# Transformer block: two FFNs, mLSTM and attention mixer, modulated residuals

A Trainium2 kernel in raw Bass, and a series of changes to it. Each change is traced through the code, then its result is given.

The kernel keeps 640 tokens in SBUF as eight 128-row chunks `x[:, k, :]` and runs a feed-forward part, a mixer and a second feed-forward part, each between `normed` and `residual`. Weight tiles are split into a high part by the scalar engine and a low part by the vector engine; the tensor engine multiplies them, and tile `t` leaves its result in the two PSUM banks of `both(t.slot)`. The mixer runs 20 mLSTM units through `spread_m`, `front_of`, `decays`, `nums_of`, `outputs` and `turn_hm`, then 80 attention units through `scores`, `top`, the scalar engine's `Exp`, `divide`, `turn_p` and `values`. Attention units alternate between two sets of buffers and banks by parity; mLSTM units do so in buffers such as `sa` and `hmt` and in banks 0 to 3, and share banks 4 to 7. Every order between engines comes from counting semaphores that an instruction increments when it completes.

## The inputs

The reference program's inputs, by name, type and shape:

~~~text
x_prompt: float32 [1, 128, 1024]
x_sample: float32 [1, 512, 1024]
c: float32 [1, 1024]
cache_k: float32 [1, 1, 128, 4, 64]
cache_v: float32 [1, 1, 128, 4, 64]
state_C: float32 [1, 1, 2, 8, 64, 128]
state_n: float32 [1, 1, 2, 8, 64]
state_m: float32 [1, 1, 2, 8]
c_ctx: float32 [1024]
w_mod: float32 [1, 1024, 9216]
b_mod: float32 [1, 9216]
norm_pre: float32 [1, 3, 1024]
norm_post: float32 [1, 3, 1024]
ffn_w_in: float32 [1, 2, 1024, 5632]
ffn_w_out: float32 [1, 2, 2816, 1024]
w_in_mix: float32 [1, 1024, 6688]
mlstm_gate_bias: float32 [1, 2, 2, 8]
mlstm_norm: float32 [1, 1024]
qk_norm: float32 [1, 2, 64]
w_branch_m: float32 [1, 1024, 1024]
w_branch_a: float32 [1, 1024, 1024]
w_out: float32 [1, 1024, 1024]
~~~

## The kernel

This version passes the check below. Parts that the changes do not touch are left out, as marked.

~~~python
from contextlib import ExitStack
import numpy as np
import concourse.bass as bass
from concourse import mybir
F32 = mybir.dt.float32
F32R = mybir.dt.float32r
ALU = mybir.AluOpType
ACT = mybir.ActivationFunctionType
AX = mybir.AxisListType
P = 128
D = 1024
KC = D // P
TP, TS = 128, 512
N = TP + TS
LAG = 3
BANK_A = 2
LN_EXP = "natural_log_exp_and_others"
NT = N // P
HALF = N // 2
DFF = 2816
NJ = DFF // P
PHASES = (8, 8, 6)
PAST = 128
H, DK, DV = 8, 64, 128
AH, KVH, HD = 16, 4, 64
GRID_W = 64
EPS = 1e-6
NMOD = 9
MOD_T = 4
MOD_W = MOD_T * P
MOD_FIRST = 2 * KC // MOD_T
MOD_LATER = NMOD * KC // MOD_T - MOD_FIRST
MOD_DVE = 2
MOD_K = ((0, 3), (3, 6), (6, 8))
RAWS = 4
GROUPS = ((0, slice(0, TP)), (1, slice(TP, N)))
L_GATE, L_MQ, L_MK, L_MV, L_AV, L_AK, L_AQ, L_MO, L_BM, L_BA, L_OUT, L_END = np.cumsum(
    [0, 1, 4, 4, 8, 2, 2, 8, 8, 16, 16, 8]).tolist()
FFN_TILES = 2 * NJ + KC * len(PHASES)
T_MIX = FFN_TILES
T_FFN1 = T_MIX + L_END
T_END = T_FFN1 + FFN_TILES
ROW_M, ROW_END = 2 + 2 * NT + 4 + 7, 2 + 2 * NT + 4 + 7 + 4 + 3
QK = L_MO - L_AK
NKC = L_AQ - L_AK
UNITS = NT * 4
HEADS = NT * AH
STATES = ((0, 0), (1, 0), (0, 1), (1, 4), (0, 2), (1, 3), (0, 3), (1, 2))
C_N = 6 * P + 2 * TS
R_N = H * P + 4 * P + P
V_PRE, V_POST, V_MN, V_CC, V_QG, V_KG, V_N = 72, 96, 120, 128, 144, 145, 146
class Tile:
    def __init__(self, c, i=0):
        self.c, self.i = c, i
        self.raw, self.slot = c % RAWS, c % 2
        self.n = 4 * i + c
        self.quad = i + c // 4
        self.pair = 2 * i + c // 2
    def plus(self, k):
        return Tile(self.c + k, self.i)
def build(nc, a):
    ctx = ExitStack()
    with ctx:
        def sem(name):
            return ctx.enter_context(nc.semaphore(name))
        def at(name, shape, dt, offset):
            return nc.alloc_sbuf_tensor_at(name, shape, dt, offset=offset)
        row = N * 4
        cur = [-(-nc.sbuf_base // 64) * 64]
        def place(name, shape, dt=F32):
            t = at(name, shape, dt, cur[0])
            cur[0] += -(-int(np.prod(shape[1:])) * 4 // 32) * 32
            return t
        cst = place("cst", [P, C_N])
        rowc = place("rowc", [H, R_N])
# ... lines 76 to 85 left out
        h_at = cur[0]
        h_hi = place("h_hi", [P, KC, N], F32R)
        h_lo = place("h_lo", [P, KC, N], F32R)
        raw = [place(f"raw{s}", [P, KC, P]) for s in range(RAWS)]
# ... lines 90 to 92 left out
        sb_at = cur[0]
        sb = [place(f"sb{s}", [P, N]) for s in range(2)]
        sq_at = cur[0]
        sq = [place(f"sq{s}", [P, N]) for s in range(2)]
# ... lines 97 to 109 left out
        vrow2 = at("vrow2", [V_N - P, P], F32, r1 + MOD_FIRST * KC * MOD_W * 4 + 512)
        otok = [at(f"otok{s}", [P, D], F32, r2 + s * D * 4) for s in range(NT)]
        mkt = at("mkt", [P, NT, H * DK], F32, x_at)
        nm = at("nm", [H, 2, N], F32, x_at + 10240)
# ... lines 114 to 157 left out
        psum = ctx.enter_context(nc.psum_tensor("psum", [P, 8, 512], F32))
        def half_out(slot, h):
            return psum[:, 2 * slot + h, 0:HALF]
        def qk(n):
            return ak[:, n, :] if n < NKC else aq[:, n - NKC, :]
        def both(slot):
            return psum[:, 2 * slot:2 * slot + 2, 0:HALF]
        def flat(slot):
            return psum[:, 2 * slot:2 * slot + 2, :].rearrange("p b n -> p (b n)")
        def halves(t):
            return t.rearrange("p (h n) -> p h n", h=2)
        def mod_out(n, bank=7):
            return psum[:, bank, n:n + P]
        ld_small, ld_row, ld_x = sem("ld_small"), sem("ld_row"), [sem(f"ld_x{c}") for c in range(NT)]
        raw_in = [sem(f"raw_in{s}") for s in range(RAWS)]
# ... lines 173 to 178 left out
        mod0_mul, mod0_ev = sem("mod0_mul"), sem("mod0_ev")
        mod_mul, mod_done, mod_ev = sem("mod_mul"), sem("mod_done"), sem("mod_ev")
        mod_ready = sem("mod_ready")
        vec_t, v_ready, silc_ready = sem("vec_t"), sem("v_ready"), sem("silc_ready")
        post_ready, y_in = sem("post_ready"), sem("y_in")
        ysq_in, sq_sum, ystat_mm = sem("ysq_in"), sem("sq_sum"), sem("ystat_mm")
        x_t, x_ev = sem("x_t"), [sem("x_ev0"), sem("x_ev1")]
        sq_in, stat_mm = sem("sq_in"), sem("stat_mm")
        rb_ln, rb_ready = sem("rb_ln"), sem("rb_ready")
        pre_t, pre_h, pre_hi, h_rdy = sem("pre_t"), sem("pre_h"), sem("pre_hi"), sem("h_rdy")
        post_t, x_upd = sem("post_t"), sem("x_upd")
        g_hi_s, g_lo_s = sem("g_hi_s"), sem("g_lo_s")
        x_spill, x_back = sem("x_spill"), sem("x_back")
        tr_done, tr_ev = sem("tr_done"), sem("tr_ev")
        row_d, row_a, tok_t, tok_ev = sem("row_d"), sem("row_a"), sem("tok_t"), sem("tok_ev")
        st_in, kw_in, kv_done, st_upd = sem("st_in"), sem("kw_in"), sem("kv_done"), sem("st_upd")
        m_spread = sem("m_spread")
        front, e_min, e_exp, qw_in, s_in = (sem(n) for n in ("front", "e_min", "e_exp", "qw_in", "s_in"))
        nums, den_s, hm_in, ss_in, hm_sc, hm_t, hm_ev = (
# ... lines 198 to 202 left out
        ck_in, ck_t, ck_ev = sem("ck_in"), sem("ck_t"), sem("ck_ev")
        sc, nmx, aexp, rcp, p_nrm, atr, pta, ptb, pv, ha_ev = (sem(n) for n in (
            "sc", "nmx", "aexp", "rcp", "p_nrm", "atr", "pta", "ptb", "pv", "ha_ev"))
        mg, mg_hi, mg_lo = sem("mg"), sem("mg_hi"), sem("mg_lo")
        hah, hal, yh, yl = sem("hah"), sem("hal"), sem("yh"), sem("yl")
        ot, oe, out_st, misc_st = sem("ot"), [sem("oe0"), sem("oe1")], sem("out_st"), sem("misc_st")
        block = ctx.enter_context(nc.Block())
        @block.sync
        def _(sp):
# ... lines 212 to 214 left out
            def load_mod(n, part):
                lo, hi = MOD_K[part]
                if not (isinstance(n, int) and n == 0):
                    sp.wait_ge(mod_mul, 2 * (KC * (n - 1) + hi))
                src = pick(a["w_mod"][:, :, lo * MOD_W:hi * MOD_W], MOD_FIRST + n)
                sp.dma_start(mw[:, lo:hi, :].rearrange("p k c -> p (k c)"), src).then_inc(mod_in[part], 16)
            def pick(tiles, n):
                if isinstance(n, int):
                    return tiles[n]
                return tiles[bass.ds(n, 1)].rearrange("o p c -> p (o c)")
            sp.dma_start(vrow[:, :], a["vec_rows"][0:P]).then_inc(ld_small, 16)
            sp.dma_start(vrow2[:, :], a["vec_rows"][P:V_N]).then_inc(ld_small, 16)
# ... lines 227 to 237 left out
            def ffn(f, base):
                it = 0
                j0 = 0
                for p, nj in enumerate(PHASES):
                    def ahead(n, u):
                        if u == 0 and not (isinstance(n, int) and n in (0, MOD_LATER - 2)):
                            load_mod(n - 1, 2)
                        elif u >= 2:
# ... lines 246 to 322 left out
            for c in range(NT):
                sp.wait_ge(oe[c % 2], c // 2 + 1)
                dst = a["o_yp"][0] if c == 0 else a["o_ys"][0, (c - 1) * P:c * P]
                sp.dma_start(dst, otok[c][:, :]).then_inc(out_st, 16)
            sp.wait_ge(out_st, 16 * NT)
        @block.tensor
        def _(pe):
# ... lines 330 to 407 left out
            def ffn(f, base):
                it, j0 = 0, 0
                for p, nj in enumerate(PHASES):
                    def tiles_in(i, lo=0):
                        for u in range(lo, 4):
                            project(Tile(base + u, i), KC, h_hi, h_lo)
                        if f == 0 and p < 2:
                            sum_mod(it + i)
                    if p == 0:
                        project_two(Tile(base), Tile(base + 1), h_rdy, 16 * f)
                        tiles_in(0, 2)
                        with pe.Fori(0, nj // 2 - 1) as i:
                            tiles_in(i + 1)
                    else:
                        with pe.Fori(0, nj // 2) as i:
                            tiles_in(i)
                    if p < 2:
                        it += nj // 2
                    base += 2 * nj
                    with pe.Fori(0, 2) as i:
                        for u in range(4):
                            project(Tile(base + u, i), nj, g_hi, g_lo, g_lo_s if u == 0 else None, NJ * f + j0)
                        if f == 0:
                            sum_mod(it + i)
                    it += 2
                    base += KC
                    j0 += nj
# ... lines 435 to 443 left out
            stats(1)
            def gemm(l, hi=h_hi, lo=h_lo, ready=None, first=0):
                project(Tile(T_MIX + l), KC, hi, lo, ready, first)
            def turn(jb):
# ... lines 448 to 479 left out
            for s, (d, c) in enumerate(STATES):
# ... lines 481 to 490 left out
                last.then_inc(kv_done, 1)
            def spread_m(n):
                c, j = n // 4, n % 4
                tok = slice(c * P, (c + 1) * P)
                if n == 0:
                    pe.wait_ge(tok_ev, 2)
                else:
                    pe.wait_ge(e_min, n)
                bc = psum[:, 4, :].rearrange("p (d g t) -> p d g t", d=2, g=2)
                for hh in range(2):
                    last = mm(bc[:, :, hh, :], sel1[:, 2 * j + hh, :], nm[:, :, tok], start=True, stop=True)
                last.then_inc(m_spread, 1)
            def front_of(n):
                c, j = n // 4, n % 4
                tok = slice(c * P, (c + 1) * P)
                if n >= 1:
                    pe.wait_ge(s_in, n)
                if c > 0:
                    mm(psum[:, 5, P:3 * P].rearrange("p (d t) -> p d t", d=2), sel2[:, j, :], t1[:, :, tok],
                       start=True, stop=True)
                for hh in range(2):
                    half = slice(hh * DK, (hh + 1) * DK)
                    last = mm(psum[:, 5 + hh, 0:P], mk[half, j, tok], mq[half, j, tok], start=True, stop=True)
                last.then_inc(front, 1)
            def nums_of(n):
                c, j = n // 4, n % 4
                pe.wait_ge(s_in, n + 1)
                if n >= 2:
                    pe.wait_ge(hm_in, n - 1)
                else:
                    pe.wait_ge(st_upd, len(STATES))
                for hh in range(2):
                    half = slice(hh * DK, (hh + 1) * DK)
                    for d in range(2):
                        out = psum[:, 2 * (n % 2) + hh, d * (DV + 1):(d + 1) * (DV + 1)]
                        last = mm(out, sa[n % 2][:, (2 * d + hh) * P:(2 * d + hh + 1) * P], vt[:, c, 2 * j + hh, :],
                                  start=True, stop=(c == 0))
                        if c > 0:
                            last = mm(out, qw[half, n % 2, d, :], cs[half, d, c - 1, j, :], start=False, stop=True)
                last.then_inc(nums, 1)
            def turn_hm(n):
                pe.wait_ge(hm_sc, n + 1)
                if n >= 1:
                    pe.wait_ge(hm_ev, n)
                for hh in range(2):
                    last = tp(psum[:, 7, hh * P:(hh + 1) * P], hmt[:, n % 2, hh, :], ident)
                last.then_inc(hm_t, 1)
            spread_m(0)
            front_of(0)
            for n in range(UNITS):
                if n + 1 < UNITS:
                    spread_m(n + 1)
                    front_of(n + 1)
                nums_of(n)
                if n >= 2:
                    turn_hm(n - 2)
            pe.wait_ge(hm_in, UNITS)
            gemm(L_AV)
            turn_hm(UNITS - 2)
            turn_hm(UNITS - 1)
            def qk_stats(n):
                t = Tile(T_MIX + L_AK + n)
                pe.wait_ge(ev[t.slot], t.pair + 1)
                if n >= 1:
                    pe.wait_ge(qk_rb, n)
                    pe.wait_ge(rope, n)
                for h in range(2):
                    mm(half_out(2, h), ones_h, sq[n % 2][:, h * HALF:(h + 1) * HALF], start=True, stop=True)
                mm(psum[:, 6, :], swap, qk(n)[:, TP:N], start=True, stop=True).then_inc(qk_st, 1)
            for l in range(L_AV, L_MO):
                if l > L_AV:
                    gemm(l)
                if l in (L_AV + 1, L_AV + 2):
                    turn(12 + l - 1 - L_AV)
# ... lines 565 to 571 left out
                    pe.wait_ge(rope_out, NKC)
                    pe.wait_ge(ck_ev, 1)
                    for n in range(NKC):
                        last = tp(psum[:, 7, n * P:(n + 1) * P], ak[:, n, 0:P], ident)
                    last.then_inc(ck_t, 1)
                if l > L_AK:
                    qk_stats(l - 1 - L_AK)
            qk_stats(QK - 1)
            def scores(k):
                c, m, s = k // AH, k % AH // 2, k % 2
                half = slice(s * HD, (s + 1) * HD)
                if k >= 2:
                    pe.wait_ge(aexp, k - 1)
                else:
                    pe.wait_ge(ck_ev, 2)
                    pe.wait_ge(ak_sw, 32)
                    pe.wait_ge(rope_out, QK)
                q = aq[half, m, c * P:(c + 1) * P]
                g = m // 2
                key = g // 2 + (0 if g % 2 == s else NKC)
                if c == 0:
                    last = mm(psum[:, 4 * s, 0:P], q, ak[half, key, 0:TP], start=True, stop=True)
                else:
                    mm(psum[:, 4 * s, :], q, ak[half, key, TP:N], start=True, stop=True)
                    last = mm(psum[:, 4 * s + 1, 0:PAST], q, akc[half, m // 2, :], start=True, stop=True)
                last.then_inc(sc, 1)
            def turn_p(k):
                c, s = k // AH, k % 2
                pe.wait_ge(p_nrm, k + 1)
                if k >= 2:
                    pe.wait_ge(ha_ev, k - 1)
                for b in range(1 if c == 0 else NT):
                    bank, o = (4 * s + 2, b) if b < BANK_A else (4 * s + 3, b - BANK_A)
                    last = tp(psum[:, bank, o * P:(o + 1) * P], sa[s][:, b * P:(b + 1) * P], ident)
                last.then_inc(atr, 1)
            def values(k):
                c, m, s = k // AH, k % AH // 2, k % 2
                pe.wait_ge(pta, k + 1)
                if c > 0:
                    pe.wait_ge(ptb, k + 1 - AH)
                tiles = [0] if c == 0 else list(range(1, NT + 1))
                for b, v in enumerate(tiles):
                    last = mm(psum[s * HD:(s + 1) * HD, 4 * s + 3, 3 * P:4 * P],
                              av[:, v, (m // 2) * HD:(m // 2 + 1) * HD], sb[s][:, b * P:(b + 1) * P],
                              start=(b == 0), stop=(b == len(tiles) - 1))
                last.then_inc(pv, 1)
            scores(0)
            for k in range(HEADS):
                if k + 1 < HEADS:
                    scores(k + 1)
                if k >= 1:
                    values(k - 1)
                turn_p(k)
            values(HEADS - 1)
            for l in range(L_MO, L_BM):
                if l == L_MO:
                    pe.wait_ge(ha_ev, HEADS)
                gemm(l)
            for m in range(KC):
                gemm(L_BM + 2 * m)
                gemm(L_BM + 2 * m + 1, m_hi, m_lo, mg_lo if m == 0 else None)
            for m in range(KC):
                gemm(L_BA + 2 * m)
                gemm(L_BA + 2 * m + 1, m_hi, m_lo, hal if m == 0 else None)
            for m in range(KC):
                gemm(L_OUT + m, h_hi, h_lo, yl if m == 0 else None)
            stats_y(1)
            stats(2)
            ffn(1, T_FFN1)
            stats_y(2)
            for k in range(KC):
                pe.wait_ge(x_upd, 2 * KC + k + 1)
                for c in range(NT - 1):
                    last = tp(flat(c)[:, k * P:(k + 1) * P], x[:, k, c * P:(c + 1) * P], ident)
            last.then_inc(ot, 1)
            pe.wait_ge(oe[0], 1)
            for k in range(KC):
                last = tp(flat(0)[:, k * P:(k + 1) * P], x[:, k, (NT - 1) * P:N], ident)
            last.then_inc(ot, 1)
        @block.scalar
        def _(act):
            fn, copy = act.activation, act.copy
            def split(t):
                act.wait_ge(raw_in[t.raw], 16 * (t.quad + 1))
                act.wait_ge(tile_done, t.n + 1)
                copy(whi[t.slot][:, :, :], raw[t.raw][:, :, :]).then_inc(w_hi, 1)
            def done(t):
                act.wait_ge(tile_done, t.n + 3)
# ... lines 660 to 685 left out
            def normed(l):
                for k in range(KC):
                    act.wait_ge(pre_t, 8 * l + k + 1)
                    if k >= 2:
                        act.wait_ge(h_rdy, 8 * l + k - 1)
                    for g, cols in GROUPS:
                        last = fn(sb[k % 2][:, cols], sa[k % 2][:, cols], ACT.Identity,
                                  bias=mod[:, 3 * l * KC + k, g:g + 1], scale=pre_s[:, l, k, g:g + 1])
                    last.then_inc(pre_h, 1)
                    act.wait_ge(pre_h, 8 * l + k + 1)
                    copy(h_hi[:, k, :], sb[k % 2][:, :]).then_inc(pre_hi, 1)
            act.wait_ge(v_ready, 1)
            fn(silc[:, :, :], vT[:, V_CC:V_QG].rearrange("p (g k) -> p g k", g=2), ACT.Silu).then_inc(silc_ready, 1)
            for k in range(0, KC, 2):
                act.wait_ge(x_t, k + 1)
                copy(x[:, k, :], flat(0)[:, 0:N]).then_inc(x_ev[0], 1)
            act.wait_ge(eps_in, 2)
            act.preload_act_table_set(LN_EXP)
            stats(0, lambda k: act.wait_ge(x_ev[k % 2], k // 2 + 1))
            split(Tile(0))
# ... lines 706 to 708 left out
            def ffn(f, base):
                j0 = 0
                for p, nj in enumerate(PHASES):
                    with act.Fori(0, nj // 2) as i:
                        for u in range(4):
                            t = Tile(base + u, i)
                            s = t.c // 2 % 2
                            if u % 2 == 0:
                                done(t)
                                fn(halves(sa[s][:, :]), both(t.slot), ACT.Silu).then_inc(ev[t.slot], 1)
                                split(t.plus(2))
                            else:
                                split(t.plus(2))
                                act.wait_ge(ev[t.slot], t.pair + 1)
                                out = g_hi[:, bass.ds(2 * i + u // 2, 1), :].rearrange("p o n -> p (o n)")
                                copy(out, sb[s][:, :]).then_inc(g_hi_s, 1)
                    base += 2 * nj
                    tail = f == 1 and p == len(PHASES) - 1
                    def outs(t, m):
                        done(t)
                        if p == 0:
                            dst = y[:, bass.ds(m, 1), :].rearrange("p o (h n) -> p (o h) n", h=2)
                            copy(dst, both(t.slot)).then_inc(ev[t.slot], 1)
                    if p == len(PHASES) - 1:
                        act.preload_act_table_set(LN_EXP)
                        act.wait_ge(post_ready, 2 * f + 1)
                        for u in range(KC):
                            if u == KC - 1:
                                square_y(2 * f, u, Tile(base + u))
                            if not (tail and u >= KC - 2):
                                split(Tile(base + u + 2))
                            if u < KC - 1:
                                square_y(2 * f, u, Tile(base + u))
                    else:
                        with act.Fori(0, 2) as i:
                            for u in range(4):
                                t = Tile(base + u, i)
                                outs(t, 4 * i + u)
                                split(t.plus(2))
                    base += KC
                    j0 += nj
# ... lines 750 to 811 left out
            def inv_rms(e):
                act.wait_ge(qk_st, e + 1)
                if e >= 1:
                    act.wait_ge(rope_out, e)
                fn(halves(rb[:, :]), both(2), ACT.Ln, bias=epsc[:, 0:1]).then_inc(qk_rb, 1)
                act.wait_ge(qk_rb, e + 1)
                fn(rb[:, :], rb[:, :], ACT.Exp, scale=-0.5).then_inc(qk_rs, 1)
            for l in range(L_AV, L_MO):
                t = Tile(T_MIX + l)
                done(t)
# ... lines 822 to 827 left out
                    if n >= 2:
                        act.wait_ge(qk_st, n - 1)
                    last = fn(halves(sq[n % 2][:, :]), both(t.slot), ACT.Square)
                last.then_inc(ev[t.slot], 1)
                split(t.plus(2))
                if l > L_AK:
                    inv_rms(l - 1 - L_AK)
            inv_rms(QK - 1)
            def take_p(k):
                c, s = k // AH, k % 2
                act.wait_ge(atr, k + 1)
                if k >= 2:
                    act.wait_ge(pv, k - 1)
                w = P if c == 0 else BANK_A * P
                copy(sb[s][:, 0:w], psum[:, 4 * s + 2, 0:w]).then_inc(pta, 1)
            def store_ha(k):
                c, m, s = k // AH, k % AH // 2, k % 2
                half = slice(s * HD, (s + 1) * HD)
                act.wait_ge(pv, k + 1)
                copy(ha[half, m, c * P:(c + 1) * P], psum[half, 4 * s + 3, 3 * P:4 * P]).then_inc(ha_ev, 1)
            for k in range(HEADS):
                c, s = k // AH, k % 2
                act.wait_ge(nmx, 2 * k + 2)
                if k >= 2:
                    act.wait_ge(atr, k - 1)
                w = P if c == 0 else N
                fn(sa[s][:, 0:w], flat(2 * s)[:, 0:w], ACT.Exp, bias=amax[:, s:s + 1], scale=HD ** -0.5,
                   accum_out=asum[:, s:s + 1]).then_inc(aexp, 1)
                if k >= 1:
                    take_p(k - 1)
                if k >= 2:
                    store_ha(k - 2)
            take_p(HEADS - 1)
            store_ha(HEADS - 2)
            store_ha(HEADS - 1)
            def high(k, dst, src, ready, count, out):
                act.wait_ge(ready, count)
                copy(dst[:, k, :], src).then_inc(out, 1)
            for l in range(L_MO, L_END):
                t = Tile(T_MIX + l)
                done(t)
                if l < L_BM:
                    m = l - L_MO
                    if m >= 2:
                        act.wait_ge(mg, m - 1)
                    fn(halves(sa[m % 2][:, :]), both(t.slot), ACT.Sigmoid).then_inc(ev[t.slot], 1)
                elif l < L_OUT:
                    m, gate = (l - L_BM) % 16 // 2, (l - L_BM) % 2 == 0
                    if gate:
                        if m >= 2:
# ... lines 878 to 880 left out
                else:
                    m = l - L_OUT
                    act.wait_ge(yl, m + 1)
                    copy(halves(y[:, m, :]), both(t.slot)).then_inc(ev[t.slot], 1)
                if l == L_END - 1:
                    square_y(1, m, t)
                split(t.plus(2))
                if L_OUT <= l < L_END - 1:
                    act.wait_ge(post_ready, 2)
                    square_y(1, m, t)
                if L_MO < l <= L_BM:
                    m = l - 1 - L_MO
                    high(m, m_hi, sb[m % 2][:, :], mg, m + 1, mg_hi)
                if l == L_BA - 1:
                    for k in range(KC):
                        high(k, m_hi, ha[:, k, :], ha_ev, HEADS, hah)
                if l == L_OUT - 2:
                    act.preload_act_table_set(LN_EXP)
                    for k in range(KC - 1):
                        high(k, h_hi, y[:, k, :], y_sum, k + 1, yh)
                if l == L_OUT - 1:
                    high(KC - 1, h_hi, y[:, KC - 1, :], y_sum, KC, yh)
            root_y(1)
            stats(2, lambda k: act.wait_ge(x_upd, KC + k + 1))
# ... lines 905 to 907 left out
            for c in range(0, NT, 2):
                act.wait_ge(ot, c // (NT - 1) + 1)
                copy(otok[c][:, :], flat(c % (NT - 1))).then_inc(oe[0], 1)
        @block.vector
        def _(dve):
# ... lines 913 to 918 left out
            def split(t):
                dve.wait_ge(w_hi, t.n + 1)
                tt(wlo[t.slot][:, :, :], raw[t.raw][:, :, :], whi[t.slot][:, :, :].bitcast(F32),
                   ALU.subtract).then_inc(raw_free, 1)
            def done(t):
                dve.wait_ge(tile_done, t.n + 3)
            def inverse(n):
                dve.wait_ge(rb_ready, n + 1)
            def normed(l):
                def low(k):
                    dve.wait_ge(pre_hi, 8 * l + k + 1)
                    tt(h_lo[:, k, :], sb[k % 2][:, :], h_hi[:, k, :].bitcast(F32), ALU.subtract).then_inc(h_rdy, 1)
                for k in range(KC):
                    if k >= 2:
                        dve.wait_ge(pre_h, 8 * l + k - 1)
                    tt(sa[k % 2][:, :], x[:, k, :], rb[:, :], ALU.mult).then_inc(pre_t, 1)
                    if k >= 1:
                        low(k - 1)
                low(KC - 1)
            def add_square(l, m):
                dve.wait_ge(ysq_in, KC * l + m + 1)
                if m == 1:
                    tt(rb[:, :], sq[0][:, :], sq[1][:, :], ALU.add).then_inc(sq_sum, 1)
                elif m >= 2:
                    dve.wait_ge(sq_sum, (KC - 2) * l + m - 1)
                    tt(rb[:, :], rb[:, :], sq[m % 2][:, :], ALU.add).then_inc(sq_sum, 1)
            def residual(l):
                def add(k):
                    dve.wait_ge(post_t, 8 * l + k + 1)
                    tt(x[:, k, :], x[:, k, :], sa[k % 2][:, :], ALU.add).then_inc(x_upd, 1)
                for k in range(KC):
                    if k >= 2:
                        dve.wait_ge(x_upd, 8 * l + k - 1)
                    dve.wait_ge(y_in, KC * l + k + 1)
                    tt(sa[k % 2][:, :], y[:, k, :], rb[:, :], ALU.mult).then_inc(post_t, 1)
                    if k >= 1:
                        add(k - 1)
                add(KC - 1)
            def per_group(col):
                return vT[:, col:col + KC].rearrange("p (k o) -> p k o", o=1).broadcast_to([P, KC, 2])
            def scales(l, which):
                if which == "pre":
# ... lines 961 to 990 left out
            for k in range(1, KC, 2):
                dve.wait_ge(x_t, k + 1)
                copy(x[:, k, :], flat(1)[:, 0:N]).then_inc(x_ev[1], 1)
            dve.wait_ge(v_ready, 1)
            dve.wait_ge(silc_ready, 1)
# ... lines 996 to 1011 left out
            def ffn(f, base):
                it = j0 = 0
                for p, nj in enumerate(PHASES):
                    with dve.Fori(0, nj // 2) as i:
                        for u in range(4):
# ... lines 1017 to 1019 left out
                            if u % 2:
                                g = t.plus(-1)
                                done(t)
                                dve.wait_ge(ev[g.slot], g.pair + 1)
                                tt(halves(sb[s][:, :]), halves(sa[s][:, :]), both(t.slot), ALU.mult).then_inc(ev[t.slot], 1)
                            if f == 0 and p < 2 and u < 3:
                                multiply(it + i, u)
# ... lines 1027 to 1089 left out
            def take_turned(jb):
# ... lines 1091 to 1095 left out
                else:
                    dst = av[:, 0:NT, (jb - 12) * P:(jb - 11) * P]
                copy(dst, flat(2 + jb % 2)[:, 0:N].rearrange("p (c t) -> p c t", c=NT)).then_inc(tr_ev, 1)
            rows = [0]
            def row_step(ins, wait=True):
# ... lines 1101 to 1187 left out
            def decays(n):
                c, j = n // 4, n % 4
                dve.wait_ge(m_spread, n + 1)
                if n >= 2:
                    dve.wait_ge(nums, n - 1)
                e = sa[n % 2][:, 0:4 * P].rearrange("p (d g t) -> p d g t", d=2, g=2)
                for d in range(2):
                    for hh in range(2):
                        o = (2 * d + hh) * P
                        last = stt(e[:, d, hh, :], psum[:, 4, o:o + P], tk[:, 0, c, d, 2 * j + hh:2 * j + hh + 1],
                                   mask[d], ALU.add, ALU.min)
                last.then_inc(e_min, 1)
                dve.wait_ge(front, n + 1)
                if c > 0:
                    q = mq[:, j, c * P:(c + 1) * P].rearrange("p (o t) -> p o t", o=1).broadcast_to([P, 2, P])
                    tt(qw[:, n % 2, :, :], q, psum[:, 5, P:3 * P].rearrange("p (d t) -> p d t", d=2), ALU.mult)
                if n >= 2:
                    scale_hm(n - 2)
                dve.wait_ge(e_exp, n + 1)
                for hh in range(2):
                    s = psum[:, 5 + hh, 0:P].rearrange("p (o t) -> p o t", o=1).broadcast_to([P, 2, P])
                    last = tt(e[:, :, hh, :], e[:, :, hh, :], s, ALU.mult)
                last.then_inc(s_in, 1)
            def outputs(n):
                c, j, s = n // 4, n % 4, n % 2
                dve.wait_ge(nums, n + 1)
                v = psum[:, 2 * s:2 * s + 2, 0:2 * (DV + 1)].rearrange("p g (d v) -> p g d v", d=2)
                dv_, num = v[:, :, :, DV:DV + 1].rearrange("p g d o -> p g (d o)"), v[:, :, :, 0:DV]
                floor = tk[:, 2, c, :, 2 * j:2 * j + 2].rearrange("p d g -> p g d")
                stt(den[:, :, :], dv_, -1.0, floor, ALU.mult, ALU.max).then_inc(den_s, 1)
                dve.wait_ge(den_s, 4 * n + 1)
                tt(den[:, :, :], den[:, :, :], dv_, ALU.max).then_inc(den_s, 1)
                dve.wait_ge(den_s, 4 * n + 2)
                dve.reciprocal(den[:, :, :], den[:, :, :]).then_inc(den_s, 1)
                dve.wait_ge(den_s, 4 * n + 3)
                tmp = sb[0][:, 0:4 * P].rearrange("p (g d v) -> p g d v", g=2, d=2)
                for hh in range(2):
                    r = den[:, hh, :].rearrange("p (d o) -> p d o", o=1).broadcast_to([P, 2, DV])
                    last = tt(tmp[:, hh, :, :], num[:, hh, :, :], r, ALU.mult)
                last.then_inc(den_s, 1)
                dve.wait_ge(den_s, 4 * n + 4)
                if n >= 2:
                    dve.wait_ge(hm_t, n - 1)
                tt(hmt[:, s, :, :], tmp[:, :, 0, :], tmp[:, :, 1, :], ALU.add).then_inc(hm_in, 1)
            def scale_hm(n):
                dve.wait_ge(ss_in, 3 * n + 3)
                r = ss[:, n % 2, :].rearrange("p (g o) -> p g o", o=1).broadcast_to([P, 2, DV])
                tt(hmt[:, n % 2, :, :], hmt[:, n % 2, :, :], r, ALU.mult).then_inc(hm_sc, 1)
            dve.wait_ge(kv_done, len(STATES))
            dve.wait_ge(st_upd, len(STATES))
            for n in range(UNITS):
                decays(n)
                if n >= 1:
                    outputs(n - 1)
            outputs(UNITS - 1)
            scale_hm(UNITS - 2)
            scale_hm(UNITS - 1)
            def turn_halves(e):
                dst = qk(e)
                lat = dst[:, TP:N]
                dve.wait_ge(qk_st, e + 1)
                tt(sb[0][:, 0:TS], psum[:, 6, :], sin, ALU.mult).then_inc(rope, 1)
                tt(lat, lat, cos, ALU.mult).then_inc(rope_c, 1)
                dve.wait_ge(rope_c, 2 * e + 1)
                tt(lat, lat, sb[0][:, 0:TS], ALU.add).then_inc(rope_c, 1)
                dve.wait_ge(rope_c, 2 * e + 2)
                dve.wait_ge(qk_rs, e + 1)
                tt(dst, dst, rb[:, :], ALU.mult).then_inc(rope_out, 1)
            for l in range(L_AV, L_MO):
                split(Tile(T_MIX + l + 2))
                if l in (L_AV + 1, L_AV + 2):
                    take_turned(12 + l - 1 - L_AV)
                if l == L_AK + 1:
                    dve.wait_ge(ck_t, 1)
                    copy(akc[:, :, :].rearrange("p g s -> p (g s)"), psum[:, 7, :]).then_inc(ck_ev, 1)
                if l == L_AQ + 3:
                    dve.wait_ge(ck_t, 2)
                    copy(ko[:, :], psum[:, 7, 0:KVH * HD]).then_inc(ck_ev, 1)
                if l > L_AK:
                    turn_halves(l - 1 - L_AK)
            turn_halves(QK - 1)
            def top(k):
                c, s = k // AH, k % 2
                w = P if c == 0 else N
                dve.wait_ge(sc, k + 1)
                dve.reduce_max(amax[:, s:s + 1], flat(2 * s)[:, 0:w], AX.X).then_inc(nmx, 1)
                dve.wait_ge(nmx, 2 * k + 1)
                ts(amax[:, s:s + 1], amax[:, s:s + 1], -HD ** -0.5, None, ALU.mult).then_inc(nmx, 1)
            def divide(k):
                c, s = k // AH, k % 2
                w = P if c == 0 else N
                dve.wait_ge(aexp, k + 1)
                dve.reciprocal(arec[:, s:s + 1], asum[:, s:s + 1]).then_inc(rcp, 1)
                dve.wait_ge(rcp, k + 1)
                ts(sa[s][:, 0:w], sa[s][:, 0:w], arec[:, s:s + 1], None, ALU.mult).then_inc(p_nrm, 1)
            def take_last(k):
                s = k % 2
                dve.wait_ge(atr, k + 1)
                dve.wait_ge(pv, k - 1)
                copy(sb[s][:, BANK_A * P:N], psum[:, 4 * s + 3, 0:N - BANK_A * P]).then_inc(ptb, 1)
            for k in range(HEADS):
                top(k)
                if k - 1 >= AH:
                    take_last(k - 1)
                divide(k)
            take_last(HEADS - 1)
            def low_m(m):
                dve.wait_ge(mg_hi, m + 1)
                tt(m_lo[:, m, :], sb[m % 2][:, :], m_hi[:, m, :].bitcast(F32), ALU.subtract).then_inc(mg_lo, 1)
            for l in range(L_MO, L_END):
                t = Tile(T_MIX + l)
                split(t.plus(2))
                if l < L_BM:
                    m = l - L_MO
                    dve.wait_ge(ev[t.slot], t.pair + 1)
                    if m >= 2:
                        dve.wait_ge(mg_lo, m - 1)
                    tt(sb[m % 2][:, :], hm[:, m, :], sa[m % 2][:, :], ALU.mult).then_inc(mg, 1)
                    if m >= 1:
                        low_m(m - 1)
                elif l < L_OUT:
                    m, gate = (l - L_BM) % 16 // 2, (l - L_BM) % 2 == 0
                    if l == L_BM:
                        low_m(KC - 1)
                    if gate:
# ... lines 1313 to 1316 left out
                    else:
# ... lines 1318 to 1320 left out
                        else:
                            dve.wait_ge(mg_lo, KC)
                        tt(halves(sb[m % 2][:, :]), halves(sa[m % 2][:, :]), both(t.slot), ALU.mult).then_inc(ev[t.slot], 1)
                        dve.wait_ge(ev[t.slot], t.pair + 1)
                        tt(y[:, m, :], y[:, m, :], sb[m % 2][:, :], ALU.add).then_inc(y_sum, 1)
                if l == L_BA - 1:
                    for k in range(KC):
                        dve.wait_ge(hah, k + 1)
                        tt(m_lo[:, k, :], ha[:, k, :], m_hi[:, k, :].bitcast(F32), ALU.subtract).then_inc(hal, 1)
                if l in (L_OUT - 2, L_OUT - 1):
                    for k in range(KC - 1) if l == L_OUT - 2 else (KC - 1,):
                        dve.wait_ge(yh, k + 1)
                        tt(h_lo[:, k, :], y[:, k, :], h_hi[:, k, :].bitcast(F32), ALU.subtract).then_inc(yl, 1)
                if l > L_OUT:
                    add_square(1, l - 1 - L_OUT)
            inverse(3)
            dve.wait_ge(x_back, 16)
            residual(1)
            inverse(4)
            dve.wait_ge(x_upd, 2 * KC)
            normed(2)
            ffn(1, T_FFN1)
            inverse(5)
            residual(2)
            for c in range(1, NT, 2):
                dve.wait_ge(ot, 1)
                copy(otok[c][:, :], flat(c)).then_inc(oe[1], 1)
def constants():
    c = np.zeros((P, C_N), np.float32)
    r = np.arange(P)
    c[:, 0:P] = np.eye(P)
    c[:, P:2 * P] = 1.0 / D
    c[:, 2 * P:3 * P] = (r[:, None] // HD == r[None, :] // HD) / HD
    for p in range(P):
        if p % 32 < 16:
            c[p + 16, 3 * P + p] = -1.0
        else:
            c[p - 16, 3 * P + p] = 1.0
    c[:, 4 * P:5 * P] = np.where(r[:, None] <= r[None, :], 0.0, -1e4)
    c[:, 5 * P:6 * P] = np.where(r[:, None] >= r[None, :], 0.0, -1e4)
    tok = np.arange(TS)
    pos = np.stack([tok // GRID_W, tok % GRID_W]).astype(np.float32)
    freq = np.float32(10000.0) ** (-np.arange(16, dtype=np.float32) / np.float32(16))
    ang = pos[(r % HD) // 32] * freq[r % 16][:, None]
    c[:, 6 * P:6 * P + TS] = np.cos(ang)
    c[:, 6 * P + TS:] = np.sin(ang)
    rc = np.zeros((H, R_N), np.float32)
    for h in range(H):
        rc[h, h * P:(h + 1) * P] = 1.0
        o = H * P + (h // 2) * P + (h % 2) * DK
        rc[h, o:o + DK] = 1.0
    rc[:, H * P + 4 * P:] = 1.0
    return c, rc
def lay_out(i):
    f = lambda n: np.asarray(i[n])
    def tiles(w, order=None):
        k, n = w.shape
        w = w.reshape(k // P, P, n // P, P).transpose(2, 1, 0, 3)
        return w.reshape(n // P, P, k)
    wi = f("ffn_w_in")[0].reshape(2, D, 2, NJ, P).transpose(0, 1, 3, 2, 4).reshape(2, D, 2 * DFF)
    mix = f("w_in_mix")[0]
    sizes = (H * DK, H * DK, H * DV, H * DV, 4 * H, AH * HD, KVH * HD, KVH * HD, 2 * D)
    mq, mk, mv, mo, mg, aq, ak, av, bg = np.split(mix, np.cumsum(sizes)[:-1], axis=1)
    gates = np.tile(mg.reshape(D, 4, 1, H), (1, 1, 4, 1)).reshape(D, P)
    def paired(g, w):
        return np.stack([tiles(g), tiles(w)], 1).reshape(2 * KC, P, D)
    w_mix = np.concatenate([
        tiles(gates), tiles(mq), tiles(mk), tiles(mv), tiles(av), tiles(ak), tiles(aq), tiles(mo),
# ... lines 1389 to 1394 left out
    cst, rowc = constants()
    return {
        "x_prompt": f("x_prompt"), "x_sample": f("x_sample"),
        "w_mod": f("w_mod")[0].reshape(KC, P, -1, MOD_W).transpose(2, 1, 0, 3).reshape(-1, P, KC * MOD_W),
# ... lines 1399 to 1405 left out
OUTS = (("o_yp", (1, TP, D)), ("o_ys", (1, TS, D)), ("o_k", (PAST, KVH * HD)), ("o_v", (PAST, KVH * HD)),
        ("o_C", (1, 1, 2, H, DK, DV)), ("o_n", (1, 1, 2, H, DK)), ("o_m", (1, 1, 2, H)))
def kernel(**inputs):
# ... lines 1409 to 1412 left out
    for name, v in lay_out(inputs).items():
        v = np.ascontiguousarray(v)
        arrays[f"in_{name}"] = v
        a[name] = nc.dram_tensor(f"in_{name}", v.shape, mybir.dt.from_np(v.dtype), kind="ExternalInput").ap()
    for name, shape in OUTS:
        a[name] = nc.dram_tensor(name, shape, F32, kind="ExternalOutput").ap()
    a["x_keep"] = nc.dram_tensor("x_keep", (P, KC * N), F32, kind="Internal").ap()
# ... lines 1420 to 1426 left out
~~~

## The check

Each version is built for the chip and then run in the instruction-level simulator with its race detector on. The run must end, and the outputs must be finite and agree with the reference within bounds. A version can fail by a data race (a PSUM bank conflict among them), a semaphore race, a deadlock, NaN or inf, wrong values, a read of memory that it has not written, or a refusal by the build. The simulator fills memory that was never written with NaN and refuses most reads of bytes that still belong to an earlier tile.

## Change 1, to the kernel above

~~~diff
--- before.py
+++ after.py
@@ -622,10 +622,10 @@
                 if k >= 1:
                     values(k - 1)
                 turn_p(k)
+            pe.wait_ge(ha_ev, HEADS - 1)
+            gemm(L_MO)
             values(HEADS - 1)
-            for l in range(L_MO, L_BM):
-                if l == L_MO:
-                    pe.wait_ge(ha_ev, HEADS)
+            for l in range(L_MO + 1, L_BM):
                 gemm(l)
             for m in range(KC):
                 gemm(L_BM + 2 * m)
@@ -692,8 +692,9 @@
                         last = fn(sb[k % 2][:, cols], sa[k % 2][:, cols], ACT.Identity,
                                   bias=mod[:, 3 * l * KC + k, g:g + 1], scale=pre_s[:, l, k, g:g + 1])
                     last.then_inc(pre_h, 1)
-                    act.wait_ge(pre_h, 8 * l + k + 1)
-                    copy(h_hi[:, k, :], sb[k % 2][:, :]).then_inc(pre_hi, 1)
+                    if k % 2 == 0:
+                        act.wait_ge(pre_h, 8 * l + k + 1)
+                        copy(h_hi[:, k, :], sb[k % 2][:, :]).then_inc(pre_hi, 1)
             act.wait_ge(v_ready, 1)
             fn(silc[:, :, :], vT[:, V_CC:V_QG].rearrange("p (g k) -> p g k", g=2), ACT.Silu).then_inc(silc_ready, 1)
             for k in range(0, KC, 2):
@@ -926,6 +927,9 @@
                 dve.wait_ge(rb_ready, n + 1)
             def normed(l):
                 def low(k):
+                    if k % 2:
+                        dve.wait_ge(pre_h, 8 * l + k + 1)
+                        copy(h_hi[:, k, :], sb[k % 2][:, :]).then_inc(pre_hi, 1)
                     dve.wait_ge(pre_hi, 8 * l + k + 1)
                     tt(h_lo[:, k, :], sb[k % 2][:, :], h_hi[:, k, :].bitcast(F32), ALU.subtract).then_inc(h_rdy, 1)
                 for k in range(KC):
@@ -1296,6 +1300,8 @@
                 tt(m_lo[:, m, :], sb[m % 2][:, :], m_hi[:, m, :].bitcast(F32), ALU.subtract).then_inc(mg_lo, 1)
             for l in range(L_MO, L_END):
                 t = Tile(T_MIX + l)
+                if l == L_END - 1:
+                    add_square(1, KC - 2)
                 split(t.plus(2))
                 if l < L_BM:
                     m = l - L_MO
@@ -1331,7 +1337,7 @@
                     for k in range(KC - 1) if l == L_OUT - 2 else (KC - 1,):
                         dve.wait_ge(yh, k + 1)
                         tt(h_lo[:, k, :], y[:, k, :], h_hi[:, k, :].bitcast(F32), ALU.subtract).then_inc(yl, 1)
-                if l > L_OUT:
+                if L_OUT < l < L_END - 1:
                     add_square(1, l - 1 - L_OUT)
             inverse(3)
             dve.wait_ge(x_back, 16)
~~~

The change runs `gemm(L_MO)` before `values(HEADS - 1)`, moves the odd-`k` copies into `h_hi` from the scalar to the vector engine, and moves `add_square(1, KC - 2)` ahead of the last `split`. Two things are to be checked: whether each `pre_hi` wait in `low(k)` implies that the copy of `h_hi[:, k, :]` has landed, and whether `gemm(L_MO)` writes only PSUM banks whose attention readers have finished.

In `low(k)` the wait is `dve.wait_ge(pre_hi, 8 * l + k + 1)`. Two engines now increment `pre_hi`: the scalar engine after copies 0, 2, 4, 6 and the vector engine after copies 1, 3, 5, 7. Take `l` = 0. Copy 0 brings `pre_hi` to 1, `low(0)` brings `h_rdy` to 1, the `k` = 2 multiply brings `pre_t` to 3, and the vector engine enters `low(1)`.

The scalar engine's `k` = 2 pass needs from the vector engine only `pre_t` at 3 and `h_rdy` at 1, so its copy can take `pre_hi` to 2 while the vector copy of `h_hi[:, 1, :]` still runs. The wait for 2 then passes on the wrong copy. Queue order does not help: the Trainium skill, "VectorE: DVE Perf Modes", states that a read straight after a write on that engine can be stale without a semaphore.

`gemm(L_MO)` is tile 97, slot 1, banks 2 and 3. Unit 79 uses banks 4 to 7, and `ha_ev` at 79 follows unit 78's reads, so this place holds. The semaphore `pre_hi` is raced.

Verdict: it fails with a semaphore race.

Result: the version failed with a semaphore race.

~~~text
SemaphoreRace: Activation (I-10381) increments semaphore 146:pre_hi from 2 to 3 and is not ordered after DVE (I-12846)'s wait for it >= 2, which can be met by DVE (I-12844) (incremented it to 2) and also by this update: on hardware the wait may pass after either.
~~~

## Change 2, to the kernel above

~~~diff
--- before.py
+++ after.py
@@ -185,7 +185,7 @@
         x_t, x_ev = sem("x_t"), [sem("x_ev0"), sem("x_ev1")]
         sq_in, stat_mm = sem("sq_in"), sem("stat_mm")
         rb_ln, rb_ready = sem("rb_ln"), sem("rb_ready")
-        pre_t, pre_h, pre_hi, h_rdy = sem("pre_t"), sem("pre_h"), sem("pre_hi"), sem("h_rdy")
+        pre_t, pre_h, pre_hi, h_rdy = sem("pre_t"), sem("pre_h"), [sem("pre_hi0"), sem("pre_hi1")], sem("h_rdy")
         post_t, x_upd = sem("post_t"), sem("x_upd")
         g_hi_s, g_lo_s = sem("g_hi_s"), sem("g_lo_s")
         x_spill, x_back = sem("x_spill"), sem("x_back")
@@ -622,10 +622,10 @@
                 if k >= 1:
                     values(k - 1)
                 turn_p(k)
+            pe.wait_ge(ha_ev, HEADS - 1)
+            gemm(L_MO)
             values(HEADS - 1)
-            for l in range(L_MO, L_BM):
-                if l == L_MO:
-                    pe.wait_ge(ha_ev, HEADS)
+            for l in range(L_MO + 1, L_BM):
                 gemm(l)
             for m in range(KC):
                 gemm(L_BM + 2 * m)
@@ -692,8 +692,9 @@
                         last = fn(sb[k % 2][:, cols], sa[k % 2][:, cols], ACT.Identity,
                                   bias=mod[:, 3 * l * KC + k, g:g + 1], scale=pre_s[:, l, k, g:g + 1])
                     last.then_inc(pre_h, 1)
-                    act.wait_ge(pre_h, 8 * l + k + 1)
-                    copy(h_hi[:, k, :], sb[k % 2][:, :]).then_inc(pre_hi, 1)
+                    if k % 2 == 0:
+                        act.wait_ge(pre_h, 8 * l + k + 1)
+                        copy(h_hi[:, k, :], sb[k % 2][:, :]).then_inc(pre_hi[0], 1)
             act.wait_ge(v_ready, 1)
             fn(silc[:, :, :], vT[:, V_CC:V_QG].rearrange("p (g k) -> p g k", g=2), ACT.Silu).then_inc(silc_ready, 1)
             for k in range(0, KC, 2):
@@ -926,7 +927,10 @@
                 dve.wait_ge(rb_ready, n + 1)
             def normed(l):
                 def low(k):
-                    dve.wait_ge(pre_hi, 8 * l + k + 1)
+                    if k % 2:
+                        dve.wait_ge(pre_h, 8 * l + k + 1)
+                        copy(h_hi[:, k, :], sb[k % 2][:, :]).then_inc(pre_hi[1], 1)
+                    dve.wait_ge(pre_hi[k % 2], 4 * l + k // 2 + 1)
                     tt(h_lo[:, k, :], sb[k % 2][:, :], h_hi[:, k, :].bitcast(F32), ALU.subtract).then_inc(h_rdy, 1)
                 for k in range(KC):
                     if k >= 2:
@@ -1296,6 +1300,8 @@
                 tt(m_lo[:, m, :], sb[m % 2][:, :], m_hi[:, m, :].bitcast(F32), ALU.subtract).then_inc(mg_lo, 1)
             for l in range(L_MO, L_END):
                 t = Tile(T_MIX + l)
+                if l == L_END - 1:
+                    add_square(1, KC - 2)
                 split(t.plus(2))
                 if l < L_BM:
                     m = l - L_MO
@@ -1331,7 +1337,7 @@
                     for k in range(KC - 1) if l == L_OUT - 2 else (KC - 1,):
                         dve.wait_ge(yh, k + 1)
                         tt(h_lo[:, k, :], y[:, k, :], h_hi[:, k, :].bitcast(F32), ALU.subtract).then_inc(yl, 1)
-                if l > L_OUT:
+                if L_OUT < l < L_END - 1:
                     add_square(1, l - 1 - L_OUT)
             inverse(3)
             dve.wait_ge(x_back, 16)
~~~

The change runs `gemm(L_MO)` before `values(HEADS - 1)`, gives the vector engine the odd-`k` copies into `h_hi` with `pre_hi` split in two, and moves `add_square(1, KC - 2)` earlier. Two things are to be checked: whether `ha_ev` at `HEADS - 1` implies that all readers of the banks `gemm(L_MO)` writes are done, and whether `pre_hi[k % 2]` at `4 * l + k // 2 + 1` implies copy `k` has landed.

`gemm(L_MO)` is tile 68 + 29 = 97, slot 1, so its result lies in `both(1)`, banks 2 and 3. Attention unit `k` uses banks `4 * s` to `4 * s + 3`: unit 78 has 0 to 3, unit 79 has 4 to 7. `store_ha(79)` needs `pv` at 80, which only `values(79)`, now behind the gemm, supplies. The 79 increments of `ha_ev` are therefore those of units 0 to 78. `store_ha(78)` waited for `values(78)`, which waited for `pta` at 79 and `ptb` at 63, the counts of `take_p(78)` and `take_last(78)`. All readers of banks 2 and 3 are done.

Each call of `normed` adds four to `pre_hi[0]`, all from the scalar engine, and four to `pre_hi[1]`, all from the vector engine. For even `k`, copy `k + 2` sits behind `h_rdy` at `8 * l + k + 1`, that is, behind `low(k)`. For odd `k`, copy `k + 2` is issued after the wait in `low(k)`. No later copy can fill the count, so `4 * l + k // 2 + 1` means copy `k` has landed. The scalar engine calls `square_y(1, 6, t)` before its split of tile 146, for which the vector engine's split of that tile waits, so the moved `add_square(1, 6)` adds no wait that this split did not already imply.

Verdict: it passes the check.

Result: the version passed the check.

## Change 3, on top of change 2

~~~diff
--- before.py
+++ after.py
@@ -49,6 +49,11 @@
 C_N = 6 * P + 2 * TS
 R_N = H * P + 4 * P + P
 V_PRE, V_POST, V_MN, V_CC, V_QG, V_KG, V_N = 72, 96, 120, 128, 144, 145, 146
+def unit(k):
+    q = k // 2
+    return (q % 2, q // 2) if q < AH else (q // (AH // 2), q % (AH // 2))
+def latents(k):
+    return sum(unit(j)[0] > 0 for j in range(k + 1))
 class Tile:
     def __init__(self, c, i=0):
         self.c, self.i = c, i
@@ -578,7 +583,7 @@
                     qk_stats(l - 1 - L_AK)
             qk_stats(QK - 1)
             def scores(k):
-                c, m, s = k // AH, k % AH // 2, k % 2
+                c, m, s = *unit(k), k % 2
                 half = slice(s * HD, (s + 1) * HD)
                 if k >= 2:
                     pe.wait_ge(aexp, k - 1)
@@ -596,7 +601,7 @@
                     last = mm(psum[:, 4 * s + 1, 0:PAST], q, akc[half, m // 2, :], start=True, stop=True)
                 last.then_inc(sc, 1)
             def turn_p(k):
-                c, s = k // AH, k % 2
+                c, s = unit(k)[0], k % 2
                 pe.wait_ge(p_nrm, k + 1)
                 if k >= 2:
                     pe.wait_ge(ha_ev, k - 1)
@@ -605,10 +610,10 @@
                     last = tp(psum[:, bank, o * P:(o + 1) * P], sa[s][:, b * P:(b + 1) * P], ident)
                 last.then_inc(atr, 1)
             def values(k):
-                c, m, s = k // AH, k % AH // 2, k % 2
+                c, m, s = *unit(k), k % 2
                 pe.wait_ge(pta, k + 1)
                 if c > 0:
-                    pe.wait_ge(ptb, k + 1 - AH)
+                    pe.wait_ge(ptb, latents(k))
                 tiles = [0] if c == 0 else list(range(1, NT + 1))
                 for b, v in enumerate(tiles):
                     last = mm(psum[s * HD:(s + 1) * HD, 4 * s + 3, 3 * P:4 * P],
@@ -616,9 +621,10 @@
                               start=(b == 0), stop=(b == len(tiles) - 1))
                 last.then_inc(pv, 1)
             scores(0)
+            scores(1)
             for k in range(HEADS):
-                if k + 1 < HEADS:
-                    scores(k + 1)
+                if k + 2 < HEADS:
+                    scores(k + 2)
                 if k >= 1:
                     values(k - 1)
                 turn_p(k)
@@ -835,31 +841,33 @@
                     inv_rms(l - 1 - L_AK)
             inv_rms(QK - 1)
             def take_p(k):
-                c, s = k // AH, k % 2
+                c, s = unit(k)[0], k % 2
                 act.wait_ge(atr, k + 1)
                 if k >= 2:
                     act.wait_ge(pv, k - 1)
                 w = P if c == 0 else BANK_A * P
                 copy(sb[s][:, 0:w], psum[:, 4 * s + 2, 0:w]).then_inc(pta, 1)
             def store_ha(k):
-                c, m, s = k // AH, k % AH // 2, k % 2
+                c, m, s = *unit(k), k % 2
                 half = slice(s * HD, (s + 1) * HD)
                 act.wait_ge(pv, k + 1)
                 copy(ha[half, m, c * P:(c + 1) * P], psum[half, 4 * s + 3, 3 * P:4 * P]).then_inc(ha_ev, 1)
-            for k in range(HEADS):
-                c, s = k // AH, k % 2
+            def exponentials(k):
+                c, s = unit(k)[0], k % 2
                 act.wait_ge(nmx, 2 * k + 2)
                 if k >= 2:
                     act.wait_ge(atr, k - 1)
                 w = P if c == 0 else N
                 fn(sa[s][:, 0:w], flat(2 * s)[:, 0:w], ACT.Exp, bias=amax[:, s:s + 1], scale=HD ** -0.5,
                    accum_out=asum[:, s:s + 1]).then_inc(aexp, 1)
+            exponentials(0)
+            exponentials(1)
+            for k in range(HEADS):
+                take_p(k)
+                if k + 2 < HEADS:
+                    exponentials(k + 2)
                 if k >= 1:
-                    take_p(k - 1)
-                if k >= 2:
-                    store_ha(k - 2)
-            take_p(HEADS - 1)
-            store_ha(HEADS - 2)
+                    store_ha(k - 1)
             store_ha(HEADS - 1)
             def high(k, dst, src, ready, count, out):
                 act.wait_ge(ready, count)
@@ -1271,14 +1279,14 @@
                     turn_halves(l - 1 - L_AK)
             turn_halves(QK - 1)
             def top(k):
-                c, s = k // AH, k % 2
+                c, s = unit(k)[0], k % 2
                 w = P if c == 0 else N
                 dve.wait_ge(sc, k + 1)
                 dve.reduce_max(amax[:, s:s + 1], flat(2 * s)[:, 0:w], AX.X).then_inc(nmx, 1)
                 dve.wait_ge(nmx, 2 * k + 1)
                 ts(amax[:, s:s + 1], amax[:, s:s + 1], -HD ** -0.5, None, ALU.mult).then_inc(nmx, 1)
             def divide(k):
-                c, s = k // AH, k % 2
+                c, s = unit(k)[0], k % 2
                 w = P if c == 0 else N
                 dve.wait_ge(aexp, k + 1)
                 dve.reciprocal(arec[:, s:s + 1], asum[:, s:s + 1]).then_inc(rcp, 1)
@@ -1289,11 +1297,14 @@
                 dve.wait_ge(atr, k + 1)
                 dve.wait_ge(pv, k - 1)
                 copy(sb[s][:, BANK_A * P:N], psum[:, 4 * s + 3, 0:N - BANK_A * P]).then_inc(ptb, 1)
+            top(0)
+            top(1)
             for k in range(HEADS):
-                top(k)
-                if k - 1 >= AH:
+                if k >= 1 and unit(k - 1)[0] > 0:
                     take_last(k - 1)
                 divide(k)
+                if k + 2 < HEADS:
+                    top(k + 2)
             take_last(HEADS - 1)
             def low_m(m):
                 dve.wait_ge(mg_hi, m + 1)
~~~

The change alternates prompt and latent attention units through `unit(k)` and runs `scores`, `top` and `exponentials` two units ahead. Two things are to be checked: whether the score banks, `amax`, `asum` and `sa[s]` of unit `k` have had their last read before unit `k + 2` overwrites them, and whether `ptb` at `latents(k)` implies that `take_last(k)` has filled `sb[s]`.

`scores(k + 2)` waits for `aexp` at `k + 1`. The Trainium skill, "PSUM — Partial Sum Buffer", calls the scalar engine's queue strict FIFO, so `exponentials(k)` has then read banks `4 * s` and `4 * s + 1`; its own wait for `nmx` at `2 * k + 2` puts `top(k)` before it. `top(k + 2)` overwrites `amax` after `divide(k)`, which waited for the same `aexp` count. `exponentials(k + 2)` overwrites `asum` and `sa[s]` behind `atr` at `k + 1`: `turn_p(k)` has read `sa[s]`, and it waited for `p_nrm` at `k + 1`, so `divide(k)` has read `asum`. Each buffer's last read comes first.

`unit(k)` alternates `c` = 0 and 1 in pairs for `k` below 32, then runs `c` = 2 to 4. `take_last` is called in rising `k` exactly where `unit(k)[0] > 0`, so its call for unit `k` is increment number `latents(k)`: 1 for unit 2, 64 for unit 79. Up to unit 78, unit `k`'s call precedes `divide(k + 1)`, and unit 79's follows the loop; each waits only for `turn_p(k)` and `values(k - 2)`, both earlier on the tensor queue than `values(k)`. `values(k)` therefore finds `sb[s]` filled.

Verdict: it passes the check.

Result: the version passed the check.
